# Residual trunk: gated mixer, two feed-forward blocks and a convolution module

A Trainium2 kernel in raw Bass, and a series of changes to it. Each change is traced through the code, then its result is given.

The kernel streams its weights as units of 128 by 1024 values through four slots of `raw`, which Sync reloads once the low part of the slot's unit is taken. Scalar writes the high part of a unit into `w_hi`, and Vector, or Pool for the quads from `Q_POOL0` to `Q_POOL1 - 1`, subtracts it to give `w_lo`, so that Tensor forms each product from three matmuls into the eight banks of `acc`. The stages follow each other: the mixer, a feed-forward block, the convolution module and a second feed-forward block, each with a norm whose gain row Pool loads into `gpost`. Three scopes of SBUF tensors follow one another over the same memory. All order between engines comes from counted semaphores: each producer adds to one, and each consumer waits for a count worked out from quad, slot, chunk and token tile.

## The inputs

The reference program's inputs, by name, type and shape:

~~~text
x: float32 [1, 256, 2048]
ab_norm_pre: float32 [1, 2048]
ab_w_in: float32 [1, 2048, 3072]
a_w_group: float32 [1, 4, 256, 256]
a_scale: float32 [1, 1024]
b_ln_g: float32 [1, 1024]
b_ln_b: float32 [1, 1024]
b_w_s: float32 [1, 4, 128, 128]
b_b_s: float32 [1, 4, 128]
ab_w_out: float32 [1, 2048, 2048]
ab_norm_post: float32 [1, 2048]
c_norm_pre: float32 [1, 2048]
c_w_pw1: float32 [1, 2048, 4096]
c_b_pw1: float32 [1, 4096]
c_w_dw: float32 [1, 31, 2048]
c_b_dw: float32 [1, 2048]
c_ln_g: float32 [1, 2048]
c_ln_b: float32 [1, 2048]
c_w_pw2: float32 [1, 2048, 2048]
c_b_pw2: float32 [1, 2048]
c_norm_post: float32 [1, 2048]
f_norm_pre: float32 [2, 2048]
f_w_gate: float32 [2, 2048, 5632]
f_w_up: float32 [2, 2048, 5632]
f_w_down: float32 [2, 5632, 2048]
f_norm_post: float32 [2, 2048]
~~~

## The kernel

This version passes the check below. Parts that the changes do not touch are left out, as marked.

~~~python
from contextlib import ExitStack
import concourse.bass as bass
import numpy as np
from concourse import mybir
F32 = mybir.dt.float32
F32R = mybir.dt.float32r
ALU = mybir.AluOpType
ACT = mybir.ActivationFunctionType
AX = mybir.AxisListType
P = 128
D = 2048
SEQ = 256
T = SEQ // P
KT = D // P
DA = D // 2
DFF = 5632
FT = DFF // P
WINDOWS = (2, 4, 8, 16)
HEADS = 4
TAPS = 31
PAD = TAPS - 1
EPS = 1e-6
UNIT = 1024
BANK = 512
FFC = DFF // BANK
CC = 256
CCH = D // CC
Q_V = 0
Q_CONST = 4
Q_A = 5
Q_U = 9
Q_OUT = 13
Q_F0 = Q_OUT + 8
Q_FF = FFC * KT // 4
Q_DOWN = 2 * FT // 4
# ... lines 36 to 38 left out
Q_END = Q_F1 + Q_FF + Q_DOWN
Y_LAST = [(Q_OUT + 3, Q_OUT + 7), (Q_F0 + Q_FF + FFC - 1, Q_PW1 - 1), (Q_PW2 + 3, Q_F1 - 1), (Q_F1 + Q_FF + FFC - 1, Q_END - 1)]
SQ_ORDER = [0, 1, 2, 3, 4, 5, CCH - 1, CCH - 2]
SQ_POOL = CCH - 2
Q_POOL0, Q_POOL1 = Q_PW1, Q_PW2 + 1
V_PRE = {"ab": 0, "f0": 16, "c": 32, "f1": 48}
V_ASCALE = 64
V_BA, V_BG, V_BDW, V_LNG, V_LNB = 72, 88, 104, 120, 136
V_ALL = 152
def hi_count(q, s):
    return q * 4 + (s + 1)
def used_count(q, s):
    before_consts = isinstance(q, int) and q < Q_CONST
    return (q if before_consts else q - 1) * 4 + (s + 1)
def lo_count(q, s, after_pool=False):
    return (q - (Q_POOL1 - Q_POOL0 if after_pool else 0)) * 4 + (s + 1)
def y_square(e, t, c):
    at = 2 * t + c if c < 2 else 2 + c + t * (6 if e == 1 else 2)
    return 8 + 16 * e + at
def x_square(b, t, c):
    if b == 0:
        return 4 * t + c
    return 8 + 16 * (b - 1) + (6 * (t + 1) + c if b == 2 else 8 + 4 * t + c)
def by_tile_halves(t, c):
    return 4 * (c // 2) + 2 * t + c % 2
def added(b, t, c):
    return 8 * (b - 1) + (4 * t + c if b % 2 == 0 else by_tile_halves(t, c)) + 1
def turned(b, t, c):
    return 8 * b + (2 * c + t if b == 0 else 4 * t + c if b == 2 else by_tile_halves(t, c)) + 1
def parted(b, t, c):
    return 8 * b + (2 * c + t if b == 0 else by_tile_halves(t, c)) + 1
def lo_pool_count(q, s):
    return (q - Q_POOL0) * 4 + (s + 1)
def trunk(nc, d_x, d_units, d_vecs, d_taps, d_ident, d_bs, d_lng, d_lnb, d_bpw2, d_post, d_out):
    with ExitStack() as ctx:
        sb = lambda name, shape, dt=F32: ctx.enter_context(nc.sbuf_tensor(name, shape, dt))
        sem = lambda name: ctx.enter_context(nc.semaphore(name))
# ... lines 76 to 97 left out
        acc = ctx.enter_context(nc.psum_tensor("acc", [P, 8, BANK], F32))
        with ExitStack() as m:
            mb = lambda name, shape, dt=F32: m.enter_context(nc.sbuf_tensor(name, shape, dt))
# ... lines 101 to 112 left out
        with ExitStack() as m:
            mb = lambda name, shape, dt=F32: m.enter_context(nc.sbuf_tensor(name, shape, dt))
# ... lines 115 to 123 left out
            sq = mb("sq", [P, 2, 2, SEQ])
            prod = mb("prod", [P, 4, SEQ])
            conv_sum = mb("conv_sum", [P, 2, SEQ])
            sq_sum = mb("sq_sum", [P, 2, SEQ])
            one_mean = mb("one_mean", [P, 1])
            cst = mb("cst", [P, T, 2])
            cvar = mb("cvar", [P, T, 2])
            crs = mb("crs", [P, T])
            diag = mb("diag", [P, 2, SEQ])
            bias_rows = mb("bias_rows", [2 * 32, D], F32R)
            ones_r = mb("ones_r", [2 * 32, P], F32R)
        with ExitStack() as m:
            mb = lambda name, shape, dt=F32: m.enter_context(nc.sbuf_tensor(name, shape, dt))
            hT_hi = mb("hT_hi", [P, FT, SEQ], F32R)
            hT_lo = mb("hT_lo", [P, FT, SEQ], F32R)
        raw_landed = [sem(f"raw_landed{s}") for s in range(4)]
        x_landed = [[sem(f"x_landed{t}{h}") for h in range(2)] for t in range(T)]
        vecs_landed = sem("vecs_landed")
        ident_landed = sem("ident_landed")
        post_landed = sem("post_landed")
        bs_landed = sem("bs_landed")
        lngb_landed = sem("lngb_landed")
        taps_landed = sem("taps_landed")
        bpw2_landed = sem("bpw2_landed")
        bias_cleared = sem("bias_cleared")
        bias_hi_ready = sem("bias_hi_ready")
        bias_lo_ready = sem("bias_lo_ready")
        out_stored = sem("out_stored")
        hi_ready = sem("hi_ready")
        lo_ready = sem("lo_ready")
        lo_ready_pool = sem("lo_ready_pool")
        units_used = sem("units_used")
        consts_set = sem("consts_set")
        w_s_masked = sem("w_s_masked")
        y0_ready = sem("y0_ready")
        squared = sem("squared")
# ... lines 160 to 221 left out
        def y_bank(par, t, c):
            return 4 * (par if c >= 2 else 1 - par) + 2 * t + c % 2
        def turn_bank(b, par, t, c):
            return y_bank(par, t, c) if b else 4 + 2 * t + c % 2
        def wait_sum(eng, t, ready0, count0, q):
            if t == 0:
                eng.wait_ge(ready0, count0)
            else:
                eng.wait_ge(units_used, used_count(q, 3))
        def wait_y(eng, e, j, t):
            wait_sum(eng, t, y0_ready, 2 * e + j + 1, Y_LAST[e][j])
        def pairs(bank):
            return acc[:, bank, :].rearrange("p (k n) -> p k n", n=P)
        block = ctx.enter_context(nc.Block())
        @block.sync
        def _(sp):
            def load(q, s):
                sp.dma_start(raw[:, s, :], d_units[q * 4 + s]).then_inc(raw_landed[s], 16)
            def load_x(t, h):
                hs = slice(h * UNIT, (h + 1) * UNIT)
                sp.dma_start(x[:, t, hs], d_x[t * P:(t + 1) * P, hs]).then_inc(x_landed[t][h], 16)
            sp.dma_start(ident[:], d_ident).then_inc(ident_landed, 16)
            load_x(0, 0)
            load(0, 0)
            sp.dma_start(vecs[:], d_vecs).then_inc(vecs_landed, 16)
            load_x(1, 0)
            for s in range(1, 4):
                load(0, s)
            load_x(0, 1)
            load_x(1, 1)
            with sp.Fori(1, Q_POOL0 + 1) as q:
                for s in range(4):
                    sp.wait_ge(lo_ready, lo_count(q - 1, s))
                    load(q, s)
            with sp.Fori(Q_POOL0 + 1, Q_POOL1 + 1) as q:
                for s in range(4):
                    sp.wait_ge(lo_ready_pool, lo_pool_count(q - 1, s))
                    load(q, s)
            with sp.Fori(Q_POOL1 + 1, Q_END) as q:
                for s in range(4):
                    sp.wait_ge(lo_ready, lo_count(q - 1, s, True))
                    load(q, s)
            for t in range(T):
                for c in range(4):
                    cs = slice(c * BANK, (c + 1) * BANK)
                    sp.wait_ge(x_ready, added(4, t, c))
                    sp.dma_start(d_out[t * P:(t + 1) * P, cs], x[:, t, cs]).then_inc(out_stored, 16)
            sp.wait_ge(out_stored, 16 * 4 * T)
        @block.gpsimd
        def _(pool):
            def inv_root(ready, count, out, var, done):
                pool.wait_ge(ready, count)
                nc.gpsimd.tensor_tensor(out, var, pow_exp[:].to_broadcast([P, out.shape[-1]]), ALU.pow).then_inc(done, 1)
            def load_post(e):
                if e:
                    pool.wait_ge(y_gained, 8 * e)
                pool.dma_start(gpost[:], d_post[e:e + 1, :].to_broadcast([P, D])).then_inc(post_landed, 16)
            def norm_in(b):
                for t in range(T):
                    inv_root(x_var_ready, 2 * b + t + 1, x_rs[:, t:t + 1], x_var[:, t, 1:2], x_rs_ready)
            def split(q, s):
                pool.wait_ge(hi_ready, hi_count(q, s))
                nc.gpsimd.tensor_tensor(w_lo[:, s, :], raw[:, s, :], w_hi[:, s, :],
                                        ALU.subtract).then_inc(lo_ready_pool, 1)
            def norm_out(e):
                y = [(y_var_ready, 2 * e + t + 1, y_rs[:, t:t + 1], y_var[:, t, 1:2], y_rs_ready) for t in range(T)]
                x_ = [(x_var_ready, 2 * e + t + 3, x_rs[:, t:t + 1], x_var[:, t, 1:2], x_rs_ready) for t in range(T)]
                if e == 1:
                    inv_root(*y[0])
                    split(Q_PW1, 0)
                    inv_root(*x_[0])
                    inv_root(*y[1])
                    split(Q_PW1, 1)
                    inv_root(*x_[1])
                    split(Q_PW1, 2)
                    split(Q_PW1, 3)
                else:
                    for root in y if e == 3 else y + x_:
                        inv_root(*root)
            nc.gpsimd.memset(pow_exp[:], -0.5).then_inc(consts_set, 1)
            nc.gpsimd.memset(ones[:], 1.0).then_inc(consts_set, 1)
            pool.wait_ge(consts_set, 1)
            norm_in(0)
            load_post(0)
            pool.dma_start(bs[:], d_bs[0:1].to_broadcast([P, HEADS, P])).then_inc(bs_landed, 16)
            pool.wait_ge(raw_landed[3], 16 * (Q_CONST + 1))
            w_s = raw[:, 3, BANK:].rearrange("p (h n) -> p h n", h=HEADS)
            nc.gpsimd.affine_select(out=w_s, in_=w_s, compare_op=ALU.is_ge, fill=0.0, base=0,
                                    pattern=[[0, HEADS], [1, P]], channel_multiplier=-1).then_inc(w_s_masked, 1)
            pool.wait_ge(rs_spread, 1)
            pool.dma_start(tok[:, 0:DA], d_lng[0:1, :].to_broadcast([P, DA])).then_inc(lngb_landed, 16)
            pool.dma_start(tok[:, DA:D], d_lnb[0:1, :].to_broadcast([P, DA])).then_inc(lngb_landed, 16)
            for t in range(T):
                inv_root(v_var_ready, t + 1, ln_rs[:, t:t + 1], ln_var[:, t:t + 1], v_rs_ready)
            norm_out(0)
            load_post(1)
            norm_out(1)
            wait_y(pool, 1, 1, 1)
            nc.gpsimd.memset(g_now[:, :, 0:PAD], 0.0).then_inc(consts_set, 1)
            nc.gpsimd.memset(g_last[:, :, 0:PAD], 0.0).then_inc(consts_set, 1)
            nc.gpsimd.memset(one_mean[:], 1.0 / D).then_inc(consts_set, 1)
            with pool.Fori(Q_PW1 + 1, Q_PW2) as q:
                for s in range(4):
                    split(q, s)
            pool.wait_ge(gate_ready, CCH)
            for n in range(2):
                nc.gpsimd.tensor_tensor(g_last[:, n, PAD:], lin[:, 1, n, :], sig[:, 1, n, :],
                                        ALU.mult).then_inc(glu_last_ready, 1)
            for c in range(1, SQ_POOL):
                pool.wait_ge(conv_ready, 2 * (c + 1))
                pool.wait_ge(sq_ready, c + 1)
                if c > 1:
                    pool.wait_ge(sq_added, 2 * (c - 1))
                first = (conv[:, 0:2, :], sq[:, 0]) if c == 1 else (conv_sum[:], sq_sum[:])
                nc.gpsimd.tensor_tensor(conv_sum[:], first[0], conv[:, 2 * c:2 * c + 2, :], ALU.add).then_inc(sq_added, 1)
                nc.gpsimd.tensor_tensor(sq_sum[:], first[1], sq[:, c % 2], ALU.add).then_inc(sq_added, 1)
            for s in range(4):
                split(Q_PW2, s)
            pool.wait_ge(bias_hi_ready, 3)
            pool.wait_ge(lo_ready_pool, lo_pool_count(Q_PW2, 3))
            nc.gpsimd.tensor_tensor(bias_rows[32:33, :], tok[32:33, :], bias_rows[32:33, :],
                                    ALU.subtract).then_inc(bias_lo_ready, 1)
            pool.wait_ge(bias_lo_ready, 1)
            load_post(2)
            inv_root(cvar_ready, 1, crs[:], cvar[:, :, 1], crs_ready)
            norm_out(2)
            load_post(3)
            norm_out(3)
        @block.scalar
        def _(act):
            def split(q, s, gain=None, dst=None):
                act.wait_ge(raw_landed[s], (q + 1) * 16)
                if dst is None and not (isinstance(q, int) and q == 0):
                    act.wait_ge(units_used, used_count(q - (2 if isinstance(q, int) and q == Q_A else 1), s))
                out = w_hi[:, s, :] if dst is None else dst[:, s, :]
                scale = 1.0 if gain is None else vecs[:, gain:gain + 1]
                nc.scalar.activation(out, raw[:, s, :], ACT.Copy, scale=scale).then_inc(hi_ready, 1)
            def split_quad(q, gain=None, k0=0):
                for s in range(4):
                    split(q, s, None if gain is None else gain + k0 + s)
            def square(n, src, total):
                if n >= 2:
                    act.wait_ge(squared, n - 1)
                nc.scalar.activation(junk[:, n % 2, :], src, ACT.Square, accum_out=total).then_inc(squared, 1)
            def square_y(e, par, t, cs):
                for c in cs:
                    j = c // 2
                    wait_y(act, e, j, t)
                    square(y_square(e, t, c), acc[:, y_bank(par, t, c), :], y_sums[:, t, c:c + 1])
            def square_x(b, t, cs):
                for c in cs:
                    if b:
                        act.wait_ge(x_ready, added(b, t, c))
                    else:
                        act.wait_ge(x_landed[t][c // 2], 16)
                    square(x_square(b, t, c), x[:, t, c * BANK:(c + 1) * BANK], x_sums[:, t, c:c + 1])
            def hi_xT(b, par, t, cs, gain=None):
                for c in cs:
                    act.wait_ge(x_turned, turned(b, t, c))
                    src = pairs(turn_bank(b, par, t, c))
                    dst = xT_hi[:, 4 * c:4 * c + 4, t * P:(t + 1) * P]
                    if gain is None:
                        nc.scalar.activation(dst, src, ACT.Copy).then_inc(xT_hi_ready, 1)
                    else:
                        for n in range(4):
                            g = gain + 4 * c + n
                            last = nc.scalar.activation(dst[:, n, :], src[:, n, :], ACT.Copy, scale=vecs[:, g:g + 1])
                        last.then_inc(xT_hi_ready, 1)
# ... lines 390 to 409 left out
            ab = V_PRE["ab"]
            act.wait_ge(consts_set, 1)
            nc.scalar.activation(warm[:], pow_exp[:], ACT.Square)
            hi_xT(0, 1, 0, (0,))
# ... lines 414 to 439 left out
            for t in range(T):
                split(Q_A + 2, 2 * t, ab + 8 + 2 * t)
                act.wait_ge(v_normed, t + 1)
                nc.scalar.activation(vd_hi[:, t * DA:(t + 1) * DA], vm[:, t * DA:(t + 1) * DA],
                                     ACT.Copy).then_inc(v_hi_ready, 1)
                split(Q_A + 2, 2 * t + 1, ab + 9 + 2 * t)
            split_quad(Q_A + 3, ab, 12)
            split_quad(Q_U, ab, 0)
            for t in range(T):
                wait_sum(act, t, in0_ready, 2, Q_A + 3)
                for h in range(2):
                    n = t * 4 + h * 2
                    nc.scalar.activation(mix_hi[:, 8 + n:10 + n, :], acc[:, 4 + 2 * t + h, :].rearrange(
                        "p (k n) -> p k n", n=SEQ), ACT.Copy, scale=x_rs[:, t:t + 1]).then_inc(a_hi_ready, 1)
            split_quad(Q_U + 1, ab, 4)
            for g in range(4):
                act.wait_ge(pooled_ready, g + 1)
                nc.scalar.activation(vd_hi[:, g * BANK:(g + 1) * BANK], acc[:, 4 + g, :], ACT.Copy).then_inc(pd_hi_ready, 1)
            split_quad(Q_U + 2, ab, 8)
            for g in range(4):
# ... lines 460 to 470 left out
            for g in range(4):
                act.wait_ge(gated_ready, g + 1)
                nc.scalar.activation(mix_hi[:, 8 + 2 * g:10 + 2 * g, :], vm[:, g * BANK:(g + 1) * BANK].rearrange(
                    "p (k n) -> p k n", n=SEQ), ACT.Copy).then_inc(gb_hi_ready, 1)
                split(Q_OUT + 1, g)
            split_quad(Q_OUT + 2)
# ... lines 477 to 483 left out
            def ffn(layer, q0, gain, par, e):
                act.wait_ge(x_rs_ready, 2 * (e - 1) + 4)
                def silu(i, bank_par, t):
                    wait_sum(act, t, gu0_ready, i + (11 * layer + 1), i * 4 + (q0 + 3))
                    nc.scalar.activation(tok[:, t * DA + BANK:(t + 1) * DA], acc[:, 4 * bank_par + 2 * t, :],
                                         ACT.Silu, scale=x_rs[:, t:t + 1]).then_inc(silu_ready, 1)
                def hi_hid(i, bank_par, t):
                    act.wait_ge(hid_turned, i * 2 + (22 * layer + t + 1))
                    nc.scalar.activation(hT_hi[:, bass.ts(i, 4), t * P:(t + 1) * P], pairs(4 * bank_par + 2 * t),
                                         ACT.Copy).then_inc(hT_hi_ready, 1)
                def chunk(i, bank_par):
                    split_quad(i * 4 + q0, gain, 0)
# ... lines 496 to 523 left out
            square_y(1, 1, 1, (2, 3))
            split(Q_PW1, 1)
            square_x(2, 1, range(4))
            hi_xT(2, 1, 0, (0, 1), c_gain)
            hi_xT(2, 1, 1, (0, 1), c_gain)
            split(Q_PW1, 2)
            split(Q_PW1, 3)
            hi_xT(2, 1, 0, (2, 3), c_gain)
            hi_xT(2, 1, 1, (2, 3), c_gain)
            act.wait_ge(x_turned, 24)
            act.dma_start(taps[:], d_taps).then_inc(taps_landed, 16)
            for row in (0, 32):
                act.dma_start(tok[row:row + 1, :], d_bpw2[0:1, :]).then_inc(bpw2_landed, 16)
            def gate(c, par):
                split_quad(c * 2 + (Q_PW1 + 1))
                split_quad(c * 2 + (Q_PW1 + 2))
                act.wait_ge(units_used, used_count(c * 2 + (Q_PW1 + 1), 3))
                if not isinstance(c, int) or c >= 2:
                    act.wait_ge(glu_ready, c * 2 - 2)
                for n in range(2):
                    k = c * 2 + n
                    nc.scalar.activation(sig[:, par, n, :], acc[:, 4 * par + n, SEQ:2 * SEQ], ACT.Sigmoid,
                                         bias=vecs[:, bass.ds(V_BG + k, 1)])
                    last = nc.scalar.activation(lin[:, par, n, :], acc[:, 4 * par + n, 0:SEQ], ACT.Identity,
                                                bias=vecs[:, bass.ds(V_BA + k, 1)])
                last.then_inc(gate_ready, 1)
            gate(0, 0)
            gate(1, 1)
            act.wait_ge(bpw2_landed, 32)
            act.wait_ge(bias_cleared, 1)
            for row in (0, 32):
                nc.scalar.activation(bias_rows[row:row + 1, :], tok[row:row + 1, :], ACT.Copy).then_inc(bias_hi_ready, 1)
            nc.scalar.activation(ones_r[:], ones[0:64, :], ACT.Copy).then_inc(bias_hi_ready, 1)
            with act.Fori(1, CCH // 2) as n:
                gate(n * 2, 0)
                gate(n * 2 + 1, 1)
            def square_conv(place, c):
                if c == CCH - 1:
                    act.wait_ge(conv_last_ready, 2)
                else:
                    act.wait_ge(conv_ready, 2 * (c + 1))
                if 2 <= place < SQ_POOL + 2:
                    act.wait_ge(sq_added, 2 * max(place - 2, 1))
                nc.scalar.activation(sq[:, place % 2], conv[:, 2 * c:2 * c + 2, :], ACT.Square).then_inc(sq_ready, 1)
            def hi_c(k):
                act.wait_ge(c_silu, k + 1)
                nc.scalar.activation(cT_hi[:, k, :], conv[:, k, :], ACT.Copy).then_inc(cT_hi_ready, 1)
            square_conv(0, 0)
            square_conv(1, 1)
            act.wait_ge(taps_landed, 16)
            act.wait_ge(glu_last_ready, 2)
            for j in range(TAPS):
                for n in range(2):
                    i = 2 * j + n
                    if i >= 4:
                        act.wait_ge(prod_used, i - 3)
                    k = 2 * (CCH - 1) + n
                    nc.scalar.activation(prod[:, i % 4, :], g_last[:, n, j:j + SEQ], ACT.Copy,
                                         scale=taps[:, k, j:j + 1]).then_inc(prod_ready, 1)
                if j % 3 == 2 and 2 + j // 3 < SQ_POOL:
                    square_conv(2 + j // 3, 2 + j // 3)
            act.wait_ge(prod_used, 2 * TAPS)
            for n in range(2):
                k = 2 * (CCH - 1) + n
                nc.scalar.activation(conv[:, k, :], acc[:, 4, n * SEQ:(n + 1) * SEQ], ACT.Identity,
                                     bias=vecs[:, V_BDW + k:V_BDW + k + 1]).then_inc(conv_last_ready, 1)
            square_conv(6, SQ_ORDER[6])
            square_conv(7, SQ_ORDER[7])
            for k in range(KT):
                act.wait_ge(c_normed, k + 1)
# ... lines 594 to 611 left out
        def _(dve):
            steps = [0]
            def after(ins):
                steps[0] += 1
                ins.then_inc(dve_step, 1)
                dve.wait_ge(dve_step, steps[0])
            def split(q, s, gain=None, dst=None):
                dve.wait_ge(hi_ready, hi_count(q, s))
                out, hi = (w_lo, w_hi) if dst is None else dst
                if gain is None:
                    ins = nc.vector.tensor_tensor(out[:, s, :], raw[:, s, :], hi[:, s, :], ALU.subtract)
                else:
                    ins = nc.vector.scalar_tensor_tensor(out[:, s, :], raw[:, s, :], vecs[:, gain:gain + 1], hi[:, s, :],
                                                         ALU.mult, ALU.subtract)
                ins.then_inc(lo_ready, 1)
            def split_quad(q, gain=None, k0=0):
                for s in range(4):
                    split(q, s, None if gain is None else gain + k0 + s)
            def gain_y(e, par, t, cs):
                dve.wait_ge(post_landed, 16 * (e + 1))
                for c in cs:
                    dve.wait_ge(squared, y_square(e, t, c) + 1)
                    b = y_bank(par, t, c)
                    nc.vector.tensor_tensor(acc[:, b, :], acc[:, b, :], gpost[:, c * BANK:(c + 1) * BANK],
                                            ALU.mult).then_inc(y_gained, 1)
            def mean_square(sums, var, t, count, ready):
                dve.wait_ge(squared, count)
                after(nc.vector.reduce_sum(var[:, t, 0:1], sums[:, t, :], axis=AX.X))
                nc.vector.tensor_scalar(var[:, t, 1:2], var[:, t, 0:1], 1.0 / D, EPS, ALU.mult, ALU.add).then_inc(ready, 1)
            def spread_rs(b, t):
                dve.wait_ge(x_rs_ready, 2 * b + t + 1)
                nc.vector.tensor_scalar(rs_diag[:, t, :], ident[:], x_rs[:, t:t + 1], None, ALU.mult).then_inc(rs_diag_ready, 1)
            def add_y(e, par, t, cs):
                for c in cs:
                    dve.wait_ge(y_rs_ready, 2 * e + t + 1)
                    dve.wait_ge(y_gained, 8 * e + (2 * t + c if c < 2 else 2 + 2 * t + c) + 1)
                    xs = x[:, t, c * BANK:(c + 1) * BANK]
                    nc.vector.scalar_tensor_tensor(xs, acc[:, y_bank(par, t, c), :], y_rs[:, t:t + 1], xs,
                                                   ALU.mult, ALU.add).then_inc(x_ready, 1)
            def lo_xT(b, par, t, cs, gain=None):
                for c in cs:
                    dve.wait_ge(xT_hi_ready, parted(b, t, c))
                    src = pairs(turn_bank(b, par, t, c))
                    hi = xT_hi[:, 4 * c:4 * c + 4, t * P:(t + 1) * P]
                    dst = xT_lo[:, 4 * c:4 * c + 4, t * P:(t + 1) * P]
                    if gain is None:
                        nc.vector.tensor_tensor(dst, src, hi, ALU.subtract).then_inc(xT_lo_ready, 1)
                    else:
                        for n in range(4):
                            g = gain + 4 * c + n
                            last = nc.vector.scalar_tensor_tensor(dst[:, n, :], src[:, n, :], vecs[:, g:g + 1], hi[:, n, :],
                                                                  ALU.mult, ALU.subtract)
                        last.then_inc(xT_lo_ready, 1)
# ... lines 665 to 711 left out
            split_quad(Q_V + 3, ab, 12)
            dve.wait_ge(rs_spread, 1)
            nc.vector.tensor_copy(rs_row[:], acc[:, 4:5, 0:SEQ]).then_inc(rs_row_ready, 1)
            for s in range(4):
# ... lines 716 to 725 left out
            for t in range(T):
# ... lines 727 to 731 left out
                else:
                    split(Q_A + 2, 0, ab + 8)
                dve.wait_ge(lngb_landed, 32)
                after(nc.vector.tensor_tensor(vt, vt, tok[:, 0:DA], ALU.mult))
                nc.vector.tensor_tensor(vt, vt, tok[:, DA:D], ALU.add).then_inc(v_normed, 1)
                if t == 0:
                    split(Q_A + 1, 3, ab + 7)
            split(Q_A + 2, 1, ab + 9)
            for t in range(T):
                dve.wait_ge(v_hi_ready, t + 1)
                dve.wait_ge(v_normed, t + 1)
                nc.vector.tensor_tensor(vd_lo[:, t * DA:(t + 1) * DA], vm[:, t * DA:(t + 1) * DA],
                                        vd_hi[:, t * DA:(t + 1) * DA], ALU.subtract).then_inc(v_lo_ready, 1)
                split(Q_A + 2, 2 + t, ab + 10 + t)
            dve.wait_ge(bs_landed, 16)
            dve.wait_ge(v_lo_ready, 2)
            split_quad(Q_A + 3, ab, 12)
            for h in range(HEADS):
                dve.wait_ge(mixed_ready, h + 1)
                nc.vector.tensor_tensor(vm[:, h * BANK:(h + 1) * BANK].rearrange("p (k n) -> p k n", n=P), pairs(h),
                                        bs[:, h:h + 1, :].to_broadcast([P, 4, P]), ALU.add).then_inc(mixed_kept, 1)
            split_quad(Q_U, ab, 0)
            for t in range(T):
                for h in range(2):
                    n = t * 4 + h * 2
                    dve.wait_ge(a_hi_ready, 2 * t + h + 1)
                    nc.vector.scalar_tensor_tensor(mix_lo[:, 8 + n:10 + n, :], acc[:, 4 + 2 * t + h, :].rearrange(
                        "p (k n) -> p k n", n=SEQ), x_rs[:, t:t + 1], mix_hi[:, 8 + n:10 + n, :],
                        ALU.mult, ALU.subtract).then_inc(a_lo_ready, 1)
            split_quad(Q_U + 1, ab, 4)
            for g in range(4):
                dve.wait_ge(pd_hi_ready, g + 1)
                nc.vector.tensor_tensor(vd_lo[:, g * BANK:(g + 1) * BANK], acc[:, 4 + g, :],
                                        vd_hi[:, g * BANK:(g + 1) * BANK], ALU.subtract).then_inc(pd_lo_ready, 1)
            split_quad(Q_U + 2, ab, 8)
            for g in range(4):
# ... lines 768 to 778 left out
            for g in range(4):
                u = acc[:, g, :].rearrange("p (k n) -> p k n", n=SEQ)
                nc.vector.tensor_tensor(u, u, rs_row[:].to_broadcast([P, 2, SEQ]), ALU.mult).then_inc(u_scaled, 1)
            dve.wait_ge(mixed_kept, HEADS)
            for g in range(4):
# ... lines 784 to 786 left out
            for g in range(4):
                dve.wait_ge(gb_hi_ready, g + 1)
                nc.vector.tensor_tensor(mix_lo[:, 8 + 2 * g:10 + 2 * g, :], vm[:, g * BANK:(g + 1) * BANK].rearrange(
                    "p (k n) -> p k n", n=SEQ), mix_hi[:, 8 + 2 * g:10 + 2 * g, :], ALU.subtract).then_inc(gb_lo_ready, 1)
                split(Q_OUT + 1, g)
            for k in range(2, 5):
# ... lines 793 to 798 left out
            def ffn(layer, q0, gain, par, e):
                dve.wait_ge(x_rs_ready, 2 * (e - 1) + 4)
                def hidden(i, bank_par, t):
                    dve.wait_ge(silu_ready, i * 2 + (22 * layer + t + 1))
                    nc.vector.scalar_tensor_tensor(tok[:, t * DA:t * DA + BANK], acc[:, 4 * bank_par + 2 * t + 1, :],
                                                   x_rs[:, t:t + 1], tok[:, t * DA + BANK:(t + 1) * DA],
                                                   ALU.mult, ALU.mult).then_inc(hid_ready, 1)
                def lo_hid(i, bank_par, t):
                    dve.wait_ge(hT_hi_ready, i * 2 + (22 * layer + t + 1))
                    nc.vector.tensor_tensor(hT_lo[:, bass.ts(i, 4), t * P:(t + 1) * P], pairs(4 * bank_par + 2 * t),
                                            hT_hi[:, bass.ts(i, 4), t * P:(t + 1) * P], ALU.subtract).then_inc(hT_lo_ready, 1)
                def chunk(i, bank_par):
                    split_quad(i * 4 + q0, gain, 0)
# ... lines 812 to 841 left out
            mean_square(y_sums, y_var, 1, y_square(1, 1, 3) + 1, y_var_ready)
            gain_y(1, 1, 1, (2, 3))
            spread_rs(2, 0)
            add_y(1, 1, 1, range(4))
            mean_square(x_sums, x_var, 1, x_square(2, 1, 3) + 1, x_var_ready)
            spread_rs(2, 1)
            for cs in ((0, 1), (2, 3)):
                for t in range(T):
                    lo_xT(2, 1, t, cs, c_gain)
            nc.vector.memset(bias_rows[:].bitcast(F32), 0.0).then_inc(bias_cleared, 1)
            dve.wait_ge(consts_set, 5)
            dve.wait_ge(taps_landed, 16)
            def glu(c, par, g):
                dve.wait_ge(gate_ready, c + 1)
                for n in range(2):
                    nc.vector.tensor_tensor(g[:, n, PAD:], lin[:, par, n, :], sig[:, par, n, :], ALU.mult).then_inc(glu_ready, 1)
            def convolve(c):
                for n in range(2):
                    nc.vector.tensor_copy(taps_now[:, n, :], taps[:, bass.ds(c * 2 + n, 1), :].rearrange(
# ... lines 861 to 878 left out
            def chunk(c, par):
                if not isinstance(c, int) or c:
                    dve.wait_ge(conv_ready, c * 2)
                glu(c, par, g_now)
                convolve(c)
            def lo_c(k):
                dve.wait_ge(cT_hi_ready, k + 1)
                nc.vector.tensor_tensor(cT_lo[:, k, :], conv[:, k, :], cT_hi[:, k, :], ALU.subtract).then_inc(cT_lo_ready, 1)
            chunk(0, 0)
            chunk(1, 1)
            with dve.Fori(1, CCH // 2 - 1) as i:
                chunk(i * 2, 0)
                chunk(i * 2 + 1, 1)
            dve.wait_ge(conv_ready, 2 * (CCH - 2))
            glu(CCH - 2, 0, g_now)
            convolve(CCH - 2)
            dve.wait_ge(sq_summed, CCH - SQ_POOL + 1)
            after(nc.vector.tensor_copy(cst[:].rearrange("p t n -> p (t n)"), acc[:, 6, 0:2 * T]))
            after(nc.vector.tensor_tensor(cvar[:, :, 0], cst[:, :, 0], cst[:, :, 0], ALU.mult))
# ... lines 898 to 906 left out
            def centre(k):
                nc.vector.tensor_tensor(conv[:, k, :], conv[:, k, :], acc[:, 7, 0:SEQ], ALU.subtract).then_inc(c_centred, 1)
            dve.wait_ge(cst_spread, 1)
            centre(0)
# ... lines 911 to 938 left out
        def _(pe):
            mm = nc.tensor.matmul
            def wait_split(q, s):
                if isinstance(q, int) and q >= Q_POOL1:
                    pe.wait_ge(lo_ready, lo_count(q, s, True))
                elif isinstance(q, int) and q >= Q_POOL0:
                    pe.wait_ge(lo_ready_pool, lo_pool_count(q, s))
                else:
                    pe.wait_ge(lo_ready, lo_count(q, s))
            def unit_by_token(s, lhs_hi, lhs_lo, k, par, t, start, stop):
                xh, xl = lhs_hi[:, k, t * P:(t + 1) * P], lhs_lo[:, k, t * P:(t + 1) * P]
                for xs, ws in ((xh, w_hi), (xh, w_lo), (xl, w_hi)):
                    for h in range(2):
                        last = mm(acc[:, 4 * par + 2 * t + h, :], xs, ws[:, s, h * BANK:(h + 1) * BANK],
                                  start=start and ws is w_hi and xs is xh, stop=stop and xs is xl)
                return last
            def block_by_channel(s, col, k, bank, half, start, stop):
                out = acc[:, bank, half * SEQ:(half + 1) * SEQ]
                wh, wl = w_hi[:, s, col:col + P], w_lo[:, s, col:col + P]
                mm(out, wh, xT_hi[:, k, :], start=start and half == 0, stop=False, skip_group_check=True)
                mm(out, wh, xT_lo[:, k, :], start=False, stop=False, skip_group_check=True)
                return mm(out, wl, xT_hi[:, k, :], start=False, stop=stop, skip_group_check=True)
            def quad(q, lhs_hi, lhs_lo, k0, par, start=False, stop=None, before=None, after_pool=False, by_tile=False):
                order = [(t, s) for t in range(T) for s in range(4)] if by_tile else [(t, s) for s in range(4) for t in range(T)]
                for t, s in order:
# ... lines 964 to 973 left out
                    elif stop is not None and s == 3:
                        last.then_inc(stop, 1)
            def turn_x(b, par, t, cs):
                for c in cs:
                    if b == 0:
# ... lines 979 to 993 left out
            def turn_first(b, y_par):
                def before(t, s):
                    if t == 1 and s == 3:
                        turn_x(b, y_par, 0, (0, 1))
                return before
# ... lines 999 to 1013 left out
            def x_quads(q, b, y_par, par, stop, after_pool=False):
                for c in range(1, 4):
                    pe.wait_ge(xT_lo_ready, parted(b, 1, c))
                    def turn_rest(t, s):
                        if t == 0 and s >= 2:
                            turn_x(b, y_par, s - 2, (2, 3))
                    quad(q + c, xT_hi, xT_lo, 4 * c, par, stop=stop if c == 3 else None, after_pool=after_pool,
                         before=turn_rest if c == 1 and b % 2 else None)
            pe.wait_ge(ident_landed, 16)
            def turn_next(q):
                def before(t, s):
# ... lines 1025 to 1030 left out
                    if q == 3 and s == 0 and t == 0:
                        pe.wait_ge(consts_set, 2)
                        pe.wait_ge(rs_diag_ready, T)
                        mm(acc[:, 4, 0:SEQ], ones[:], tok[:, 0:SEQ], start=True, stop=True).then_inc(rs_spread, 1)
                return before
            turn_x(0, 1, 0, (0,))
# ... lines 1037 to 1106 left out
                def turn_hidden(i, bank_par):
                    for t in range(T):
                        pe.wait_ge(hid_ready, i * 2 + (22 * layer + t + 1))
                        for n in range(4):
                            last = nc.tensor.transpose(pairs(4 * bank_par + 2 * t)[:, n, :],
                                                       tok[:, t * DA + n * P:t * DA + (n + 1) * P], ident[:])
                        last.then_inc(hid_turned, 1)
                def chunk(i, bank_par):
                    for c in range(4):
                        quad(i * 4 + (q0 + c), xT_hi, xT_lo, 4 * c, bank_par, start=c == 0,
                             stop=gu0_ready if c == 3 else None, after_pool=pool)
                        if c == 0:
                            turn_hidden(i - 1, 1 - bank_par)
# ... lines 1120 to 1129 left out
                             stop=y0_ready if c == FFC - 1 else None, after_pool=pool, by_tile=j == 1 and c == FFC - 1)
                        if j == 0 and c == 0:
                            turn_hidden(FFC - 1, par)
            ffn(0, Q_F0, 1, 0, 1)
            for t in range(T):
                turn_x(2, 1, t, range(4))
            def add_bias(j):
                for t in range(T):
                    for h in range(2):
                        mm(acc[:, 4 * j + 2 * t + h, :], ones_r[:], bias_rows[:, j * UNIT + h * BANK:j * UNIT + (h + 1) * BANK],
                           start=True, stop=False)
            def conv_in(c, par, dynamic=True):
                for u in range(8):
                    s = u % 4
                    q = c * 2 + (Q_PW1 + u // 4)
                    pe.wait_ge(lo_ready_pool, lo_pool_count(q, s))
                    if not dynamic and c == 0 and u % 2 == 0:
                        pe.wait_ge(xT_lo_ready, parted(2, 1, u // 2))
                    for kk in range(2):
                        k = 2 * u + kk
                        for n in range(4):
                            last = block_by_channel(s, kk * 2 * CC + n * P, k, 4 * par + n % 2, n // 2, k == 0, k == KT - 1)
                    last.then_inc(units_used, 1)
            conv_in(0, 0, False)
            conv_in(1, 1, False)
            with pe.Fori(1, CCH // 2) as i:
                pe.wait_ge(gate_ready, i * 2 - 1)
                conv_in(i * 2, 0)
                pe.wait_ge(gate_ready, i * 2)
                conv_in(i * 2 + 1, 1)
            pe.wait_ge(gate_ready, CCH)
            for i in range(2 * TAPS):
                pe.wait_ge(prod_ready, i + 1)
                mm(acc[:, 4, (i % 2) * SEQ:(i % 2 + 1) * SEQ], ident[:], prod[:, i % 4, :], start=i == 0,
                   stop=i >= 2 * TAPS - 2, skip_group_check=True).then_inc(prod_used, 1)
            def sum_channels(n, values, squares, ready, squares_ready):
                for square in range(2):
                    pe.wait_ge(*(squares_ready if square else ready))
                    for b in range(2):
                        src = squares[:, b, :] if square else values[:, b, :]
                        for t in range(T):
                            last = mm(acc[:, 6, 2 * t + square:2 * t + square + 1], src[:, t * P:(t + 1) * P], one_mean[:],
                                      start=n + square + b + t == 0, stop=n == 2 and b == 1, skip_group_check=True)
                last.then_inc(sq_summed, 1)
            pe.wait_ge(consts_set, 5)
            by_pool = (sq_added, 2 * (SQ_POOL - 1))
            sum_channels(0, conv_sum, sq_sum, by_pool, by_pool)
            for n in (1, 2):
                if n == 2:
                    pe.wait_ge(bias_lo_ready, 1)
                    add_bias(0)
                place = SQ_POOL - 1 + n
                c = SQ_ORDER[place]
                sum_channels(n, conv[:, 2 * c:2 * c + 2, :], sq[:, place % 2],
                             (conv_last_ready, 2) if c == CCH - 1 else (conv_ready, 2 * (c + 1)), (sq_ready, place + 1))
            for i in range(2):
                pe.wait_ge(cst_diag_ready, i + 1)
                mm(acc[:, 7 - i, 0:SEQ], ones[:], diag[:, i, :], start=True, stop=True).then_inc(cst_spread, 1)
            for j in range(2):
                if j:
                    add_bias(1)
                for c in range(4):
                    end = j == 1 and c == 3
                    ready = (lambda t, s: pe.wait_ge(cT_lo_ready, 4 * c + s + 1)) if j == 0 else None
                    quad(Q_PW2 + 4 * j + c, cT_hi, cT_lo, 4 * c, j, stop=y0_ready if c == 3 else None,
# ... lines 1195 to 1205 left out
def by_k(w, cols):
    k, n = w.shape
    return w.reshape(k // P, P, n // cols, cols).transpose(2, 0, 1, 3)
# ... lines 1209 to 1215 left out
    def ffn(i):
        gate_up = np.concatenate([by_k(f_w_gate[i], BANK), by_k(f_w_up[i], BANK)], axis=3)
        return [gate_up.reshape(-1, P, UNIT), by_k(f_w_down[i], UNIT).reshape(-1, P, UNIT)]
# ... lines 1219 to 1222 left out
def columns(v):
    return v.reshape(-1, P).T
def kernel(x, ab_norm_pre, ab_w_in, a_w_group, a_scale, b_ln_g, b_ln_b, b_w_s, b_b_s, ab_w_out, ab_norm_post,
# ... lines 1226 to 1246 left out
    args = [nc.dram_tensor("in_" + n, v.shape, mybir.dt.from_np(v.dtype), kind="ExternalInput").ap() for n, v in arrays.items()]
    out = nc.dram_tensor("out", (SEQ, D), F32, kind="ExternalOutput").ap()
# ... lines 1249 to 1252 left out
~~~

## The check

Each version is built for the chip and then run in the instruction-level simulator with its race detector on. The run must end, and the outputs must be finite and agree with the reference within bounds. A version can fail by a data race (a PSUM bank conflict among them), a semaphore race, a deadlock, NaN or inf, wrong values, a read of memory that it has not written, or a refusal by the build. The simulator fills memory that was never written with NaN and refuses most reads of bytes that still belong to an earlier tile.

## Change 1, to the kernel above

~~~diff
--- before.py
+++ after.py
@@ -262,11 +262,11 @@
                     sp.wait_ge(lo_ready, lo_count(q - 1, s, True))
                     load(q, s)
             for t in range(T):
-                for c in range(4):
-                    cs = slice(c * BANK, (c + 1) * BANK)
-                    sp.wait_ge(x_ready, added(4, t, c))
-                    sp.dma_start(d_out[t * P:(t + 1) * P, cs], x[:, t, cs]).then_inc(out_stored, 16)
-            sp.wait_ge(out_stored, 16 * 4 * T)
+                for h in range(2):
+                    hs = slice(h * UNIT, (h + 1) * UNIT)
+                    sp.wait_ge(x_ready, added(4, t, 2 * h + 1))
+                    sp.dma_start(d_out[t * P:(t + 1) * P, hs], x[:, t, hs]).then_inc(out_stored, 16)
+            sp.wait_ge(out_stored, 32 * T)
         @block.gpsimd
         def _(pool):
             def inv_root(ready, count, out, var, done):
@@ -304,18 +304,19 @@
             norm_in(0)
             load_post(0)
             pool.dma_start(bs[:], d_bs[0:1].to_broadcast([P, HEADS, P])).then_inc(bs_landed, 16)
+            pool.wait_ge(rs_spread, 1)
+            pool.dma_start(tok[:, 0:DA], d_lng[0:1, :].to_broadcast([P, DA])).then_inc(lngb_landed, 16)
+            pool.dma_start(tok[:, DA:D], d_lnb[0:1, :].to_broadcast([P, DA])).then_inc(lngb_landed, 16)
             pool.wait_ge(raw_landed[3], 16 * (Q_CONST + 1))
             w_s = raw[:, 3, BANK:].rearrange("p (h n) -> p h n", h=HEADS)
             nc.gpsimd.affine_select(out=w_s, in_=w_s, compare_op=ALU.is_ge, fill=0.0, base=0,
                                     pattern=[[0, HEADS], [1, P]], channel_multiplier=-1).then_inc(w_s_masked, 1)
-            pool.wait_ge(rs_spread, 1)
-            pool.dma_start(tok[:, 0:DA], d_lng[0:1, :].to_broadcast([P, DA])).then_inc(lngb_landed, 16)
-            pool.dma_start(tok[:, DA:D], d_lnb[0:1, :].to_broadcast([P, DA])).then_inc(lngb_landed, 16)
             for t in range(T):
                 inv_root(v_var_ready, t + 1, ln_rs[:, t:t + 1], ln_var[:, t:t + 1], v_rs_ready)
             norm_out(0)
             load_post(1)
             norm_out(1)
+            load_post(2)
             wait_y(pool, 1, 1, 1)
             nc.gpsimd.memset(g_now[:, :, 0:PAD], 0.0).then_inc(consts_set, 1)
             nc.gpsimd.memset(g_last[:, :, 0:PAD], 0.0).then_inc(consts_set, 1)
~~~

The change stores the output in half rows, issues the two `tok` loads before the `w_s` masking, and adds a `load_post(2)` right after `norm_out(1)`. Two things are to be checked: whether `post_landed` reaches each count that `gain_y` waits for only once the matching row is in `gpost`, and whether `x_ready` at `added(4, t, 2 * h + 1)` covers both chunks of the stored half.

`load_post(e)` waits for `y_gained` at `8 * e`, copies row e into `gpost` and adds 16 to `post_landed`; `gain_y(e)` waits for `16 * (e + 1)`. The diff adds a `load_post(2)` and keeps the one after `pool.wait_ge(bias_lo_ready, 1)`, so five copies give 16, 32, 48, 64 and 80. Both copies of row 2 wait for `y_gained` at 16, from `gain_y(1)`, which waited for 32 only. Pool never waits on `post_landed` between them. The Trainium skill's DMA page says that writes of two transfers on one queue are unordered, so the second copy can write `gpost` while the first still does: a data race.

`gain_y(3)` waits for 64, which the repeated row 2 supplies. That fault comes later, since `load_post(3)` needs `y_gained` at 24.

`added(4, t, 2 * h + 1)` is 4t + 2h + 26, and `add_y` raises `x_ready` once per chunk in the order 4t + c. Both chunks of a half are covered.

Verdict: it fails with a data race.

Result: the version failed with a data race.

~~~text
RaceCondition: Single-core race (core 0)
WRITE(gpost) without proper synchronization with prior op WRITE(gpost) that updates post_landed to 48, but this WRITE only waited on post_landed >= 32. Both are SDMA packets (numbered per (queue, engine) ring, over the whole run, in the order their producers registered them): prior is packets on SWDGE queue 0 (qPoolDynamic) engines 0,1,2,3,4,5,6,7,8,9,10,11,12,13,14,15 (#5 on engine 0); current is packets on SWDGE queue 0 (qPoolDynamic) engines 0,1,2,3,4,5,6,7,8,9,10,11,12,13,14,15 (#6 on engine 0): same ring (engine 0), but no packet from #5 up to (not including) #6 carries DMB or WB, and a b [cut]
[cut]
~~~

## Change 2, to the kernel above

~~~diff
--- before.py
+++ after.py
@@ -145,7 +145,6 @@
         lngb_landed = sem("lngb_landed")
         taps_landed = sem("taps_landed")
         bpw2_landed = sem("bpw2_landed")
-        bias_cleared = sem("bias_cleared")
         bias_hi_ready = sem("bias_hi_ready")
         bias_lo_ready = sem("bias_lo_ready")
         out_stored = sem("out_stored")
@@ -316,10 +315,16 @@
             norm_out(0)
             load_post(1)
             norm_out(1)
+            load_post(2)
             wait_y(pool, 1, 1, 1)
             nc.gpsimd.memset(g_now[:, :, 0:PAD], 0.0).then_inc(consts_set, 1)
             nc.gpsimd.memset(g_last[:, :, 0:PAD], 0.0).then_inc(consts_set, 1)
             nc.gpsimd.memset(one_mean[:], 1.0 / D).then_inc(consts_set, 1)
+            pool.dma_start(taps[:], d_taps).then_inc(taps_landed, 16)
+            pool.wait_ge(x_turned, 24)
+            for row in (0, 32):
+                pool.dma_start(tok[row:row + 1, :], d_bpw2[0:1, :]).then_inc(bpw2_landed, 16)
+            nc.gpsimd.memset(bias_rows[:].bitcast(F32), 0.0).then_inc(consts_set, 1)
             with pool.Fori(Q_PW1 + 1, Q_PW2) as q:
                 for s in range(4):
                     split(q, s)
@@ -335,14 +340,14 @@
                 first = (conv[:, 0:2, :], sq[:, 0]) if c == 1 else (conv_sum[:], sq_sum[:])
                 nc.gpsimd.tensor_tensor(conv_sum[:], first[0], conv[:, 2 * c:2 * c + 2, :], ALU.add).then_inc(sq_added, 1)
                 nc.gpsimd.tensor_tensor(sq_sum[:], first[1], sq[:, c % 2], ALU.add).then_inc(sq_added, 1)
-            for s in range(4):
-                split(Q_PW2, s)
-            pool.wait_ge(bias_hi_ready, 3)
-            pool.wait_ge(lo_ready_pool, lo_pool_count(Q_PW2, 3))
-            nc.gpsimd.tensor_tensor(bias_rows[32:33, :], tok[32:33, :], bias_rows[32:33, :],
-                                    ALU.subtract).then_inc(bias_lo_ready, 1)
-            pool.wait_ge(bias_lo_ready, 1)
-            load_post(2)
+                if c == 3:
+                    for s in range(4):
+                        split(Q_PW2, s)
+                    pool.wait_ge(bias_hi_ready, 3)
+                    pool.wait_ge(lo_ready_pool, lo_pool_count(Q_PW2, 3))
+                    nc.gpsimd.tensor_tensor(bias_rows[32:33, :], tok[32:33, :], bias_rows[32:33, :],
+                                            ALU.subtract).then_inc(bias_lo_ready, 1)
+                    pool.wait_ge(bias_lo_ready, 1)
             inv_root(cvar_ready, 1, crs[:], cvar[:, :, 1], crs_ready)
             norm_out(2)
             load_post(3)
@@ -530,10 +535,6 @@
             split(Q_PW1, 3)
             hi_xT(2, 1, 0, (2, 3), c_gain)
             hi_xT(2, 1, 1, (2, 3), c_gain)
-            act.wait_ge(x_turned, 24)
-            act.dma_start(taps[:], d_taps).then_inc(taps_landed, 16)
-            for row in (0, 32):
-                act.dma_start(tok[row:row + 1, :], d_bpw2[0:1, :]).then_inc(bpw2_landed, 16)
             def gate(c, par):
                 split_quad(c * 2 + (Q_PW1 + 1))
                 split_quad(c * 2 + (Q_PW1 + 2))
@@ -550,7 +551,7 @@
             gate(0, 0)
             gate(1, 1)
             act.wait_ge(bpw2_landed, 32)
-            act.wait_ge(bias_cleared, 1)
+            act.wait_ge(consts_set, 6)
             for row in (0, 32):
                 nc.scalar.activation(bias_rows[row:row + 1, :], tok[row:row + 1, :], ACT.Copy).then_inc(bias_hi_ready, 1)
             nc.scalar.activation(ones_r[:], ones[0:64, :], ACT.Copy).then_inc(bias_hi_ready, 1)
@@ -580,8 +581,8 @@
                     k = 2 * (CCH - 1) + n
                     nc.scalar.activation(prod[:, i % 4, :], g_last[:, n, j:j + SEQ], ACT.Copy,
                                          scale=taps[:, k, j:j + 1]).then_inc(prod_ready, 1)
-                if j % 3 == 2 and 2 + j // 3 < SQ_POOL:
-                    square_conv(2 + j // 3, 2 + j // 3)
+                if j % 6 == 5 and 2 + j // 6 < SQ_POOL:
+                    square_conv(2 + j // 6, 2 + j // 6)
             act.wait_ge(prod_used, 2 * TAPS)
             for n in range(2):
                 k = 2 * (CCH - 1) + n
@@ -848,7 +849,6 @@
             for cs in ((0, 1), (2, 3)):
                 for t in range(T):
                     lo_xT(2, 1, t, cs, c_gain)
-            nc.vector.memset(bias_rows[:].bitcast(F32), 0.0).then_inc(bias_cleared, 1)
             dve.wait_ge(consts_set, 5)
             dve.wait_ge(taps_landed, 16)
             def glu(c, par, g):
@@ -1175,13 +1175,12 @@
             by_pool = (sq_added, 2 * (SQ_POOL - 1))
             sum_channels(0, conv_sum, sq_sum, by_pool, by_pool)
             for n in (1, 2):
-                if n == 2:
-                    pe.wait_ge(bias_lo_ready, 1)
-                    add_bias(0)
                 place = SQ_POOL - 1 + n
                 c = SQ_ORDER[place]
                 sum_channels(n, conv[:, 2 * c:2 * c + 2, :], sq[:, place % 2],
                              (conv_last_ready, 2) if c == CCH - 1 else (conv_ready, 2 * (c + 1)), (sq_ready, place + 1))
+            pe.wait_ge(bias_lo_ready, 1)
+            add_bias(0)
             for i in range(2):
                 pe.wait_ge(cst_diag_ready, i + 1)
                 mm(acc[:, 7 - i, 0:SEQ], ones[:], diag[:, i, :], start=True, stop=True).then_inc(cst_spread, 1)
~~~

The change moves the `taps`, bias-row and third `gpost` loads and the `bias_rows` clearing to earlier Pool code, puts the `Q_PW2` splits inside the summing loop, spaces out `square_conv`, and delays `add_bias(0)`. Two things are to be checked: whether every wait in the `c == 3` block can be met without `sq_added` advancing further, and whether the memory of `taps`, `tok` and `bias_rows` is free when Pool's writes begin.

After its two adds, the `c == 3` pass has brought `sq_added` to 6. `split(Q_PW2, s)` waits for `hi_ready` from the last `split_quad` of `gate(7, 1)`, and Scalar runs all eight gates before its first `square_conv`. `bias_hi_ready` at 3 comes from three activations right after `gate(1, 1)`. They wait for `bpw2_landed` at 32, from two loads, and `consts_set` at 6, from 2 + 3 + 1 memsets, all issued before Pool's `Fori`. The last two waits are on Pool's own instructions. Every wait is met with `sq_added` at 6.

The `taps` copy and the `bias_rows` memset stand behind `wait_y(pool, 1, 1, 1)`, which needs the last unit of quad `Q_PW1 - 1`. That unit ends the reads of `hT_hi` and `hT_lo`, whose scope reuses this memory. The `tok` rows wait for `x_turned` at 24, the last transpose of `turn_x(2, ...)`. Tensor issues it after `ffn(0, ...)`, and the Trainium skill's TensorE page has matmuls completing in program order, so every earlier Tensor read of `tok`, those of `turn_hidden` included, is over.

Verdict: it passes the check.

Result: the version passed the check.

## Change 3, on top of change 2

~~~diff
--- before.py
+++ after.py
@@ -1175,12 +1175,13 @@
             by_pool = (sq_added, 2 * (SQ_POOL - 1))
             sum_channels(0, conv_sum, sq_sum, by_pool, by_pool)
             for n in (1, 2):
+                if n == 2:
+                    pe.wait_ge(bias_lo_ready, 1)
+                    add_bias(0)
                 place = SQ_POOL - 1 + n
                 c = SQ_ORDER[place]
                 sum_channels(n, conv[:, 2 * c:2 * c + 2, :], sq[:, place % 2],
                              (conv_last_ready, 2) if c == CCH - 1 else (conv_ready, 2 * (c + 1)), (sq_ready, place + 1))
-            pe.wait_ge(bias_lo_ready, 1)
-            add_bias(0)
             for i in range(2):
                 pe.wait_ge(cst_diag_ready, i + 1)
                 mm(acc[:, 7 - i, 0:SEQ], ones[:], diag[:, i, :], start=True, stop=True).then_inc(cst_spread, 1)
~~~

The change moves the wait on `bias_lo_ready` and `add_bias(0)` from after the last `sum_channels` call to just before it. Two things are to be checked: whether `bias_lo_ready` can reach 1 without anything that follows from that last `sum_channels`, and whether banks 0 to 3 of `acc` are fully read before `add_bias(0)` and left alone until the `Q_PW2` quads accumulate onto them.

Ahead of the moved wait, Tensor runs `sum_channels(0, ...)`, which waits for `sq_added` at `2 * (SQ_POOL - 1)`, that is 10. Pool adds two per pass for c from 1 to 5, so the count of 10 needs pass 5. The subtraction that raises `bias_lo_ready` lies in pass 3, and Pool waits there for `bias_lo_ready` at 1 before it goes on. The semaphore is therefore at 1 when Tensor arrives, with nothing owed to the last `sum_channels`.

`add_bias(0)` writes banks 0 to 3. The gates for even c read banks 0 and 1, and Tensor passed `gate_ready` at `CCH` before the tap products. The turned x in these banks was read by `lo_xT`, and `conv_in(0, 0, False)` waited for `xT_lo_ready` up to 24, the last of them. Afterwards `sum_channels` writes bank 6 and the spreading matmuls banks 7 and 6. By the Trainium skill's PSUM page, a start clears bits in its own bank only. The `Q_PW2` quads with j = 0 then add onto the bias.

Verdict: it passes the check.

Result: the version passed the check.

## Change 4, on top of change 2

~~~diff
--- before.py
+++ after.py
@@ -130,8 +130,6 @@
             cvar = mb("cvar", [P, T, 2])
             crs = mb("crs", [P, T])
             diag = mb("diag", [P, 2, SEQ])
-            bias_rows = mb("bias_rows", [2 * 32, D], F32R)
-            ones_r = mb("ones_r", [2 * 32, P], F32R)
         with ExitStack() as m:
             mb = lambda name, shape, dt=F32: m.enter_context(nc.sbuf_tensor(name, shape, dt))
             hT_hi = mb("hT_hi", [P, FT, SEQ], F32R)
@@ -145,8 +143,6 @@
         lngb_landed = sem("lngb_landed")
         taps_landed = sem("taps_landed")
         bpw2_landed = sem("bpw2_landed")
-        bias_hi_ready = sem("bias_hi_ready")
-        bias_lo_ready = sem("bias_lo_ready")
         out_stored = sem("out_stored")
         hi_ready = sem("hi_ready")
         lo_ready = sem("lo_ready")
@@ -322,9 +318,7 @@
             nc.gpsimd.memset(one_mean[:], 1.0 / D).then_inc(consts_set, 1)
             pool.dma_start(taps[:], d_taps).then_inc(taps_landed, 16)
             pool.wait_ge(x_turned, 24)
-            for row in (0, 32):
-                pool.dma_start(tok[row:row + 1, :], d_bpw2[0:1, :]).then_inc(bpw2_landed, 16)
-            nc.gpsimd.memset(bias_rows[:].bitcast(F32), 0.0).then_inc(consts_set, 1)
+            pool.dma_start(tok[0:1, :], d_bpw2[0:1, :]).then_inc(bpw2_landed, 16)
             with pool.Fori(Q_PW1 + 1, Q_PW2) as q:
                 for s in range(4):
                     split(q, s)
@@ -343,11 +337,6 @@
                 if c == 3:
                     for s in range(4):
                         split(Q_PW2, s)
-                    pool.wait_ge(bias_hi_ready, 3)
-                    pool.wait_ge(lo_ready_pool, lo_pool_count(Q_PW2, 3))
-                    nc.gpsimd.tensor_tensor(bias_rows[32:33, :], tok[32:33, :], bias_rows[32:33, :],
-                                            ALU.subtract).then_inc(bias_lo_ready, 1)
-                    pool.wait_ge(bias_lo_ready, 1)
             inv_root(cvar_ready, 1, crs[:], cvar[:, :, 1], crs_ready)
             norm_out(2)
             load_post(3)
@@ -550,11 +539,6 @@
                 last.then_inc(gate_ready, 1)
             gate(0, 0)
             gate(1, 1)
-            act.wait_ge(bpw2_landed, 32)
-            act.wait_ge(consts_set, 6)
-            for row in (0, 32):
-                nc.scalar.activation(bias_rows[row:row + 1, :], tok[row:row + 1, :], ACT.Copy).then_inc(bias_hi_ready, 1)
-            nc.scalar.activation(ones_r[:], ones[0:64, :], ACT.Copy).then_inc(bias_hi_ready, 1)
             with act.Fori(1, CCH // 2) as n:
                 gate(n * 2, 0)
                 gate(n * 2 + 1, 1)
@@ -1136,7 +1120,7 @@
             def add_bias(j):
                 for t in range(T):
                     for h in range(2):
-                        mm(acc[:, 4 * j + 2 * t + h, :], ones_r[:], bias_rows[:, j * UNIT + h * BANK:j * UNIT + (h + 1) * BANK],
+                        mm(acc[:, 4 * j + 2 * t + h, :], ones[0:1, :], tok[0:1, j * UNIT + h * BANK:j * UNIT + (h + 1) * BANK],
                            start=True, stop=False)
             def conv_in(c, par, dynamic=True):
                 for u in range(8):
@@ -1157,6 +1141,9 @@
                 conv_in(i * 2, 0)
                 pe.wait_ge(gate_ready, i * 2)
                 conv_in(i * 2 + 1, 1)
+            pe.wait_ge(bpw2_landed, 16)
+            pe.wait_ge(gate_ready, CCH - 1)
+            add_bias(0)
             pe.wait_ge(gate_ready, CCH)
             for i in range(2 * TAPS):
                 pe.wait_ge(prod_ready, i + 1)
@@ -1179,8 +1166,6 @@
                 c = SQ_ORDER[place]
                 sum_channels(n, conv[:, 2 * c:2 * c + 2, :], sq[:, place % 2],
                              (conv_last_ready, 2) if c == CCH - 1 else (conv_ready, 2 * (c + 1)), (sq_ready, place + 1))
-            pe.wait_ge(bias_lo_ready, 1)
-            add_bias(0)
             for i in range(2):
                 pe.wait_ge(cst_diag_ready, i + 1)
                 mm(acc[:, 7 - i, 0:SEQ], ones[:], diag[:, i, :], start=True, stop=True).then_inc(cst_spread, 1)
~~~

The change drops `bias_rows` and `ones_r`, adds the bias by an fp32 matmul of one row of `ones` with row 0 of `tok`, and issues `add_bias(0)` before the tap products. Two things are to be checked: whether banks 0 to 3 of `acc` have no pending reader once `gate_ready` reaches `CCH - 1`, and whether row 0 of `tok` stays intact from `bpw2_landed` until `add_bias(1)` has read it.

`gate_ready` rises once per gate, so `CCH - 1`, that is 7, means that `gate(6, 0)` has read banks 0 and 1. The gate still to come, `gate(7, 1)`, reads banks 4 and 5. Banks 0 to 3 also held turned x, and `conv_in(0, 0, False)` waited for `xT_lo_ready` up to 24, the last `lo_xT`. `add_bias(0)` thus overwrites nothing still wanted. The tap products that follow use bank 4, the sums bank 6 and the spreading banks 7 and 6, and a start clears bits only in its own bank, as the Trainium skill's PSUM page says.

Pool loads row 0 of `tok` behind `x_turned` at 24, after the `turn_hidden` reads of layer 0. One load gives the full 16 that Tensor waits for. `ones` lies behind `consts_set` at 2, which Tensor waited for during quad 3. The writers of `tok` in the second `ffn` are `silu` and `hidden`. `silu` first needs `gu0_ready` at 12, from quads issued after `add_bias(1)`, and matmuls complete in program order. Row 0 stays intact until then.

Verdict: it passes the check.

Result: the version passed the check.

## Change 5, on top of change 2

~~~diff
--- before.py
+++ after.py
@@ -340,14 +340,14 @@
                 first = (conv[:, 0:2, :], sq[:, 0]) if c == 1 else (conv_sum[:], sq_sum[:])
                 nc.gpsimd.tensor_tensor(conv_sum[:], first[0], conv[:, 2 * c:2 * c + 2, :], ALU.add).then_inc(sq_added, 1)
                 nc.gpsimd.tensor_tensor(sq_sum[:], first[1], sq[:, c % 2], ALU.add).then_inc(sq_added, 1)
-                if c == 3:
-                    for s in range(4):
-                        split(Q_PW2, s)
-                    pool.wait_ge(bias_hi_ready, 3)
-                    pool.wait_ge(lo_ready_pool, lo_pool_count(Q_PW2, 3))
-                    nc.gpsimd.tensor_tensor(bias_rows[32:33, :], tok[32:33, :], bias_rows[32:33, :],
-                                            ALU.subtract).then_inc(bias_lo_ready, 1)
-                    pool.wait_ge(bias_lo_ready, 1)
+            for s in range(4):
+                split(Q_PW2, s)
+            pool.wait_ge(bias_hi_ready, 3)
+            pool.wait_ge(lo_ready_pool, lo_pool_count(Q_PW2, 3))
+            nc.gpsimd.tensor_tensor(bias_rows[32:33, :], tok[32:33, :], bias_rows[32:33, :],
+                                    ALU.subtract).then_inc(bias_lo_ready, 1)
+            pool.wait_ge(bias_lo_ready, 1)
+            load_post(2)
             inv_root(cvar_ready, 1, crs[:], cvar[:, :, 1], crs_ready)
             norm_out(2)
             load_post(3)
~~~

The change moves the `Q_PW2` splits and the low bias row's subtraction from the `c == 3` pass to after Pool's summing loop, followed by a `load_post(2)`. Two things are to be checked: whether `post_landed` reaches each count that `gain_y` waits for only once the matching row is in `gpost`, and whether the summing loop can finish without waiting on anything that needs the moved splits or `bias_lo_ready`.

The version it starts from already has `load_post(2)` after `norm_out(1)`, so the copies now bring rows 0, 1, 2, 2 and 3 at 16, 32, 48, 64 and 80. The first copy of row 2 is safe. The bias-row loads follow it on Pool's queue, and Pool's wait on `bias_hi_ready` stands behind `bpw2_landed` at 32; by the Trainium skill's DMA page such increments land after each engine's earlier writes. For the second copy no such wait exists: Pool goes straight on to `inv_root`. `gain_y(2)` waits for 48, met by the first copy, and for `squared` from 41 on, then reads `gpost` while the second may still be writing: a data race.

Those bytes are equal, but `gain_y(3)` waits for 64, which row 2 supplies, so it could read `gpost` before row 3 has landed. It lies later, as `load_post(3)` needs `y_gained` at 24.

The summing loop waits on `conv_ready`, `sq_ready` and `sq_added`. Scalar's squares between the taps need `prod_used`, from matmuls that Tensor issues before its wait on `bias_lo_ready`, so the loop finishes.

Verdict: it fails with a data race.

Result: the version failed with a data race.

~~~text
RaceCondition: Single-core race (core 0)
READ(gpost) without proper synchronization with prior op WRITE(gpost) that updates post_landed to 64, but this READ only waited on post_landed >= 48. The prior op is SDMA packets on SWDGE queue 0 (qPoolDynamic) engines 0,1,2,3,4,5,6,7,8,9,10,11,12,13,14,15 (#9 on engine 0).
Prior Instruction I-354 :  PL DMACopy wait:S[y_gained]>=16 out=[dt.float32@gpost_set:[[2048, 128], [1, 2048]]] in=[dt.float32@in_post_set+4096:[[0, 128], [1, 2048]]] queue=qPoolDynamic mode=Copy oob_is_err=True cce_op=AluOpType.bypass single_packet=False ant_dge_precooked=False  update:S[post_landed]+=16
[cut]
~~~
